# A change to a kernel

A Trainium2 kernel in Tile. Each change is traced through the code before it is run; then its result is given, and at the end why.

## The inputs

From the reference program:

~~~python
D_MODEL = 2048
BATCH = 1
SEQ = 256
DEPTH = 1
MIX_WIDTH = D_MODEL
HEAD_DIM = 128
ATTN_WIDTH = MIX_WIDTH // 2
ATTN_HEADS = ATTN_WIDTH // HEAD_DIM
POOL_WIDTH = MIX_WIDTH - ATTN_WIDTH
POOL_WINDOWS = (2, 4, 8, 16)
POOL_GROUPS = len(POOL_WINDOWS)
POOL_GROUP_WIDTH = POOL_WIDTH // POOL_GROUPS
IN_WIDTH = 3 * ATTN_WIDTH + POOL_WIDTH
MOBA_BLOCK = 256
MOBA_TOPK = 3
Q_CHUNK = 64
REL_BUCKETS = 32
REL_MAX_DIST = 1024
D_FF = 256 * ((8 * D_MODEL // 3 + 255) // 256)
CONV_WIDTH = 3
EPS = 1e-6
NEG = -1e30
kernel_name = 'hybrid_moba_pool_convffn'
_drawn_inputs = setup_inputs
def setup_inputs(seed: int = 0) -> dict:
    key = jax.random.key(seed)
    ks = jax.random.split(key, 16)
    f32 = jnp.float32
    nrm = lambda k, shape, s: jax.random.normal(k, shape, f32) * s
    return {
        'x': nrm(ks[0], (BATCH, SEQ, D_MODEL), 1.0),
        'attn_norm_g': 1.0 + nrm(ks[1], (DEPTH, D_MODEL), 0.02),
        'w_in': nrm(ks[2], (DEPTH, D_MODEL, IN_WIDTH), D_MODEL ** -0.5),
        'q_norm_g': 1.0 + nrm(ks[3], (DEPTH, HEAD_DIM), 0.02),
        'k_norm_g': 1.0 + nrm(ks[4], (DEPTH, HEAD_DIM), 0.02),
        'rel_bias': nrm(ks[5], (ATTN_HEADS, REL_BUCKETS), 0.5),
        'pool_w': nrm(ks[6], (DEPTH, POOL_GROUPS, POOL_GROUP_WIDTH, POOL_GROUP_WIDTH), POOL_GROUP_WIDTH ** -0.5),
        'pool_scale': 1.0 + nrm(ks[7], (DEPTH, POOL_WIDTH), 0.1),
        'w_out': nrm(ks[8], (DEPTH, MIX_WIDTH, D_MODEL), MIX_WIDTH ** -0.5),
        'ffn_norm_g': 1.0 + nrm(ks[9], (DEPTH, D_MODEL), 0.02),
        'w_up': nrm(ks[10], (DEPTH, D_MODEL, 2 * D_FF), D_MODEL ** -0.5),
        'conv_w': nrm(ks[11], (DEPTH, CONV_WIDTH, 2 * D_FF), CONV_WIDTH ** -0.5),
        'conv_b': nrm(ks[12], (DEPTH, 2 * D_FF), 0.01),
        'w_down': nrm(ks[13], (DEPTH, D_FF, D_MODEL), D_FF ** -0.5),
    }
def setup_inputs(seed=0):
    import zlib
    import numpy as np
    out = dict(_drawn_inputs(seed))
    spreads = {}
    factors = {'attn_norm_g': 4.403, 'q_norm_g': 8.0, 'k_norm_g': 8.0, 'ffn_norm_g': 4.177, 'conv_b': 8.0}
    for name, (base, spread) in spreads.items():
        noise = np.random.default_rng([zlib.crc32(name.encode()), seed]).standard_normal(out[name].shape)
        drawn = base * np.exp(spread * noise) if base else spread * noise
        out[name] = __import__('jax').numpy.asarray(drawn.astype(out[name].dtype))
    for name, factor in factors.items():
        out[name] = (out[name] * factor).astype(out[name].dtype)
    return out
~~~

## The kernel

This version passes the check below. Parts that the changes do not touch are left out, as marked.

~~~python
from contextlib import ExitStack
import numpy as np
import concourse.bass as bass
import concourse.tile as tile
from concourse import mybir
from concourse._compat import with_exitstack
F32 = mybir.dt.float32
F32R = mybir.dt.float32r
AF = mybir.ActivationFunctionType
OP = mybir.AluOpType
AX = mybir.AxisListType
P = 128
D = 2048
S = 256
NT = S // P
HD = 128
# ... lines 17 to 19 left out
NF = DFF // P
WINDOWS = (2, 4, 8, 16)
EPS = 1e-6
NEG = -1e30
L = 384
# ... lines 25 to 31 left out
C_FFN, C_PS, C_QG, C_KG, C_CW, C_CB = 0, 16, 24, 25, 26, 26 + 3 * 2 * NF
# ... lines 33 to 38 left out
STORED = ((0, 10, 0, 0, 0, 8), (0, 18, 0, 0, 2, 4), (0, 26, 0, 0, 4, 7), (0, 34, 0, 0, 6, 6), (0, 42, 0, 1, 0, 6), (0, 50, 0, 1, 2, 6), (1, 10, 1, 0, 0, 8), (1, 18, 1, 0, 2, 4), (1, 26, 1, 0, 4, 7), (1, 34, 1, 0, 6, 6), (1, 42, 1, 1, 0, 6), (1, 50, 1, 1, 2, 6), (2, 10, 2, 0, 0, 8), (2, 18, 2, 0, 2, 4), (2, 26, 2, 0, 4, 7), (2, 34, 2, 1, 1, 8))
HELD = (0, 4, 10)
KEPT = 12
HALVED = 2
TAIL = (10, 6)
SUMMED = {n: sorted(set(a + b)) for n, (a, b) in MIXED.items()}
OUT_MIXED = (1, 2, 4, 5)
OUT_SETS = {2: 1, 5: 1}
HEADS_MIXED = (3, 5, 6), (3, 4)
HEADS_SETS = {3: 1, 6: 1}, {3: 1, 4: 0}
HEADS_ORDER = range(0, KT, 2), (0, 2, 4, 6, 10, 8, 12, 14)
OUT_ORDER = (12, 14, 0, 2, 8, 4, 6, 10)
# ... lines 51 to 56 stand in the diff
        js = SUMMED[nq]
        wants = [("hid", 3 if g < len(js) and all(js[g] in m for m in MIXED[nq]) else 4)]
        wants += [("sx", 4)] if g < len(js) else []
        out.append([])
        for kind, n in wants:
            tag = next(t for t, (a, b) in free.items() if a + n <= b)
            out[-1].append((kind, tag, free[tag][0], n))
            free[tag][0] += n
    assert all(tag != "cl" or nq == 8 and g >= 6 for g, parts in enumerate(out) for _, tag, _, _ in parts), out
    return out
CELLS = {nq: cells(nq) for nq in MIXED}
def bucket(n):
# ... lines 69 to 74 left out
class Joined:
    def __init__(self, starts, *tiles):
        self.starts, self.tiles = starts, list(tiles)
    def __getitem__(self, i):
        ranged = isinstance(i[1], slice)
        t = sum((i[1].start if ranged else i[1]) >= k for k in self.starts) - 1
        d = self.starts[t]
        return self.tiles[t][(i[0], slice(i[1].start - d, i[1].stop - d) if ranged else i[1] - d) + tuple(i[2:])]
    def bitcast(self, dtype):
        return Joined(self.starts, *(t.bitcast(dtype) for t in self.tiles))
class Banks:
    def __init__(self, *tiles):
        self.tiles = tiles
# ... lines 88 to 90 left out
def layer(ctx: ExitStack, tc: tile.TileContext, xT, xtok, wts, par, rel_d, ident_d, icnt_d, out):
    nc = tc.nc
    ctx.enter_context(tc.manual_schedule())
    keep = ctx.enter_context(tc.tile_pool(name="keep", bufs=1))
    wpool = ctx.enter_context(tc.tile_pool(name="wpool", bufs=1))
    mm = ctx.enter_context(tc.tile_pool(name="mm", bufs=2, space=bass.MemoryType.PSUM))
    sm = ctx.enter_context(tc.tile_pool(name="sm", bufs=2, space=bass.MemoryType.PSUM))
    dram = ctx.enter_context(tc.tile_pool(name="dram", bufs=1, space=bass.MemoryType.DRAM))
    ectx = ExitStack()
    early = ectx.enter_context(tc.tile_pool(name="early", bufs=1))
    def acc(name):
        return mm.tile([P, 2, 512], F32, name=name, tag="acc")
    def aux(name):
        return mm.tile([P, 2, 512], F32, name=name, tag="aux", bufs=1)
    def small(name):
        return sm.tile([P, 512], F32, name=name, tag="small")
    def smalls(name):
        return Banks(small(name), small(name))
    pv = keep.tile([P, NPAR], F32, name="pv")
    def col(c):
        return pv[:, c:c + 1]
    raws, wparts, shift, late = {}, {}, {}, {}
    seven, stored = {}, {}
    def raw_tile():
        return wpool.tile([P, CH], F32, name="raw", tag="raw", bufs=RAWS)
    def load(c, pieces=1, j=0):
        if c not in raws:
            raws[c] = raw_tile()
        s = slice(j * CH // pieces, (j + 1) * CH // pieces)
# ... lines 120 to 134 left out
    held = {}
    def wpart(u, name):
        half = u % 2 ^ (u - u % 2 in seven)
        place = name, u // 2 % rings[name][0], half
        assert held.setdefault(place, u) == u or held[place] not in wparts
        held[place] = u
        return whole(u // 2, name)[:, half * HALF:(half + 1) * HALF]
    def raw(u):
        return raws[u // 2][:, (u % 2) * HALF:(u % 2 + 1) * HALF]
    def split_piece(u, lo, n, w=None):
# ... lines 145 to 147 left out
        w = raw(u)[:, lo:lo + n] if w is None else w
        nc.scalar.activation(wh, w, AF.Copy)
        nc.vector.tensor_tensor(wl, w, wh.bitcast(F32), op=OP.subtract)
    by_halves = {2}
    def raw_of(u):
        return raw(u - 1 if u - 1 in seven else u + 1 if u in seven else u)
    def split_high(u):
        wparts[u] = wpart(u, "wh"),
        nc.scalar.activation(wparts[u][0], raw_of(u), AF.Copy)
    def in_place(u):
        return u - u % 2 in seven and u // 2 not in stored
    def split_low(u):
        c = u // 2
        if in_place(u) or c in by_halves:
            nc.vector.tensor_tensor(wpart(u, "wl"), raw_of(u), wparts[u][0].bitcast(F32), op=OP.subtract)
# ... lines 163 to 166 left out
        else:
            nc.vector.tensor_tensor(whole(c, "wl"), raws[c], whole(c, "wh").bitcast(F32), op=OP.subtract)
# ... lines 169 to 178 left out
    def pair_sums(w, t13):
        nc.vector.tensor_tensor(t13, w[:, 512:1536], w[:, :1024], op=OP.subtract)
    def last_sums(w, t13):
        nc.vector.tensor_tensor(w[:, 1024:1536], w[:, 1024:1536], t13[:, :512], op=OP.subtract)
        nc.vector.tensor_tensor(w[:, 1536:], w[:, 1536:], w[:, 1024:1536], op=OP.subtract)
    def early_load(c):
        w = late["early"] = keep.tile([P, CH], F32, name="w", tag="cl")
        nc.sync.dma_start(w, wts[c])
    def early_sums():
        w = late["early"]
# ... lines 189 to 191 left out
    def early_store(c, part):
# ... lines 193 to 195 left out
        s = slice(0, HALF) if part == 0 else slice(HALF, 3 * HALF)
# ... lines 197 to 199 left out
    def both(parts, w, low=True):
        nc.scalar.activation(parts[0], w, AF.Copy)
        if low:
            nc.vector.tensor_tensor(parts[1], w, parts[0].bitcast(F32), op=OP.subtract)
    def only_low(parts, w):
        nc.vector.tensor_tensor(parts[1], w, parts[0].bitcast(F32), op=OP.subtract)
    def seven_high(u):
        if u // 2 in stored:
            return
        both(late["s"][seven[u]][1], raw(u + 1), low=False)
    def seven_low(u):
# ... lines 211 to 213 left out
        nc.vector.tensor_tensor(l, raw(u + 1), h.bitcast(F32), op=OP.subtract)
        release(u // 2)
    def release(c):
        raws.pop(c)
        next(loads, None)
    def tok_half(u, act, k0, ps, first, last):
        wh, wl = wparts.pop(u)
        for k in range(2):
            for n, (a, w) in enumerate(((0, wh), (1, wh), (0, wl))):
                for t in range(NT):
                    nc.tensor.matmul(ps[:, t, :], act[:, k0 + k, a, t * P:(t + 1) * P], w[:, k * 512:(k + 1) * 512],
                                     start=(first and k == 0 and n == 0), stop=(last and k == 1 and n == 2))
    def tok_tile(w, act, k, ps, first, last):
        for n, (a, i) in enumerate(((0, 0), (1, 0), (0, 1))):
            for t in range(NT):
                nc.tensor.matmul(ps[:, t, :], act[:, k, a, t * P:(t + 1) * P], w[i],
                                 start=(first and n == 0), stop=(last and n == 2))
    def feat_mm(ps, wh, wl, act, ks, first, last):
        for n, (ws, k) in enumerate(ks):
            nc.tensor.matmul(ps, wh[:, ws], act[:, k, :, :],
                             start=(first and n == 0), stop=False, skip_group_check=True)
            nc.tensor.matmul(ps[:, S:], wl[:, ws], act[:, k, 0, :], start=False,
                             stop=(last and n == len(ks) - 1), skip_group_check=True)
    def feat_sum(ps, wh, wl, act, ks, first, last):
        for n, (ws, k) in enumerate(ks):
            for i, (w, a) in enumerate(((wh, 0), (wh, 1), (wl, 0))):
                nc.tensor.matmul(ps, w[:, ws], act[:, k, a, :], start=(first and n == 0 and i == 0),
                                 stop=(last and n == len(ks) - 1 and i == 2))
    def feat_half(u, act, k0, ps, first, last):
        wh, wl = wparts.pop(u)
        for m in range(2):
            feat_mm(ps[:, m, :], wh, wl, act,
                    [(slice(k * 256 + m * P, k * 256 + (m + 1) * P), k0 + k) for k in range(4)],
# ... lines 247 to 253 left out
    def c_tiles(name, tail):
        return Joined((0, KEPT), c_head(name), c_tail(tail))
# ... lines 256 to 259 left out
    xsq = keep.tile([P, 2, 4 * S], F32, name="xsq", tag="cl"), early.tile([P, 2, 4 * S], F32, name="xsq", tag="s0")
    ident = keep.tile([P, P], F32, name="ident")
# ... lines 262 to 269 left out
    def load_xT(k0, k1):
        c = slice((k0 - 1) * S, (k1 - 1) * S) if k0 else slice(G0, W0 + 512)
        nc.sync.dma_start(xboth[:, c], xT[:, c])
    PAIRS = range(6, KT, 2)
    def x_high(k):
        nc.scalar.activation(xh[:, k, 0, :], xin(k), AF.Copy, scale=gain(k))
    def x_low(k):
        nc.vector.scalar_tensor_tensor(xh[:, k, 1, :], xin(k), gain(k),
                                       xh[:, k, 0, :].bitcast(F32), op0=OP.mult, op1=OP.subtract)
# ... lines 279 to 283 left out
    ps = small("ps_start")
# ... lines 285 to 297 left out
    nc.vector.tensor_scalar(xh[:, 0, 0, :], xin(0), gain(0), None, op0=OP.mult)
# ... lines 299 to 313 left out
    rel = early.tile([NH, 32], F32, name="rel")
    rsb = early.tile([NH, L], F32, name="rsb", tag="e", bufs=2)
    icnt = early.tile([P, 4, S], F32, name="icnt")
    band = dram.tile([NH, BAND, L], F32, name="band")
    def load_consts():
        nc.sync.dma_start(pv, par)
        nc.sync.dma_start(rel, rel_d)
        nc.sync.dma_start(ident, ident_d)
    def load_late():
        nc.sync.dma_start(icnt, icnt_d)
    def bias_rows():
        nc.gpsimd.memset(rsb, NEG)
        nc.gpsimd.tensor_copy(rsb[:, S - 16:S], rel[:, 16:])
        runs = {}
        for m in range(S - 16):
            runs.setdefault(bucket(S - 1 - m), []).append(m)
# ... lines 330 to 347 stand in the diff
    def mean_sq(dst, ps):
        nc.vector.tensor_scalar(dst, ps, 1.0 / D, EPS, op0=OP.mult, op1=OP.add)
    st = {}
    few = keep.tile([P, ROW - 16], F32, name="few")
    qs = few[:, :1]
    e1 = keep.tile([P, NT], F32, name="e1")
    r1 = keep.tile([P, NT], F32, name="r1")
    rrow = keep.tile([P, S], F32, name="rrow", tag="rrow")
    xsum = early.tile([P, S], F32, name="xsum")
    def squares(a, n0, n1):
        return xsq[a // 2][:, a % 2, n0:n1]
    def square(a):
        n = min(4 * S, G0 - 4 * a * S)
        nc.scalar.activation(squares(a, 0, n), xboth[:, 4 * a * S:4 * a * S + n], AF.Square)
        if n < 4 * S:
            nc.scalar.activation(squares(a, n, 4 * S), xin(0), AF.Square)
    def add_squares(a, b, n):
        nc.vector.tensor_tensor(squares(a, 0, n), squares(a, 0, n), b, op=OP.add)
    def stats1():
        ps = small("ps_row")
        nc.tensor.matmul(ps[:, :S], ones, xsum, start=True, stop=True)
        t = early.tile([P, S], F32, name="trow")
        mean_sq(t, ps[:, :S])
        t1 = early.tile([P, NT], F32, name="t1")
        d = early.tile([P, P], F32, name="diag")
        for h in range(NT):
            nc.vector.tensor_tensor_reduce(d, t[:, h * P:(h + 1) * P], ident, 1.0, 0.0, op0=OP.mult, op1=OP.add,
                                           accum_out=t1[:, h:h + 1])
        nc.vector.tensor_scalar(e1, t1, EPS, None, op0=OP.mult)
        rsqrt(r1, t1, NT, early, "n")
        nc.vector.tensor_scalar(qs, col(C_QG), HD ** -0.5, None, op0=OP.mult)
        st["trow"] = t
# ... lines 380 to 448 stand in the diff
        nc.gpsimd.memset(t_[:, :, :PAD], 0.0)
    def each(ps):
        return (0, 1) if isinstance(ps, Banks) else (slice(0, 2),)
    def halves_high(dst, ps):
        for m in each(ps):
            nc.scalar.activation(dst[:, m, :], ps[:, m, S:], AF.Copy)
    def halves_low(dst, ps):
        for m in each(ps):
            nc.vector.tensor_tensor(dst[:, m, :], ps[:, m, :S], dst[:, m, :], op=OP.add)
    def add_halves(dst, ps):
        halves_high(dst, ps)
        halves_low(dst, ps)
    def pool_window(ps, g):
        s = early.tile([P, 2, S], F32, name="pst", tag=("sq", "hn")[g % 2])
        eng = nc.gpsimd if g else nc.vector
        add_halves(s, ps)
        eng.tensor_tensor(pa[0][:, :, PAD:], s, rrow[:, None, :].to_broadcast([P, 2, S]), op=OP.mult)
        cur, d, i = pa[0], 1, 1
        while d < WINDOWS[g]:
            nxt = pa[i]
            eng.tensor_tensor(nxt[:, :, PAD:], cur[:, :, PAD:], cur[:, :, PAD - d:PAD + S - d], op=OP.add)
            cur, d, i = nxt, 2 * d, 3 - i
        eng.tensor_tensor(s, cur[:, :, PAD:], icnt[:, g:g + 1, :].to_broadcast([P, 2, S]), op=OP.mult)
        eng.tensor_tensor(s, s, pa[0][:, :, PAD:], op=OP.subtract)
        st["win", g] = s
    def pool_mixed(g):
        s = st.pop(("win", g))
        c = slice(8 + 2 * g, 10 + 2 * g)
        nc.scalar.activation(st["cat"][:, c, 0, :], s, AF.Copy)
        nc.vector.tensor_tensor(st["cat"][:, c, 1, :], s, st["cat"][:, c, 0, :].bitcast(F32), op=OP.subtract)
    def pool_half(u, g0):
        wh, wl = wparts.pop(u)
        cat = st["cat"]
        for i in range(2):
            g = g0 - i
            if g == 1:
                ps = [small("ps_pool")[:, :S] for m in range(2)]
            else:
                t = (aux if g == 2 else acc)("ps_pool")
                ps = [t[:, m, :S] for m in range(2)]
            for m in range(2):
                feat_sum(ps[m], wh, wl, cat,
                         [(slice((2 * i + k) * 256 + m * P, (2 * i + k) * 256 + (m + 1) * P), 8 + 2 * g + k)
                          for k in range(2)], True, True)
            st["pool", i] = ps
        for i in range(2):
            g, ps = g0 - i, st.pop(("pool", i))
            parts = [(8 + 2 * g + m, ps[m], col(C_PS + 2 * g + m)) for m in range(2)]
            for k, src, gc in parts:
                nc.scalar.activation(cat[:, k, 0, :], src, AF.Copy, scale=gc)
            for k, src, gc in parts:
                nc.vector.scalar_tensor_tensor(cat[:, k, 1, :], src, gc, cat[:, k, 0, :].bitcast(F32),
                                               op0=OP.mult, op1=OP.subtract)
# ... lines 502 to 504 left out
    def tok_block(act, ks, post, alloc=acc):
        box, runs = {}, []
        for i, k0 in enumerate(ks):
# ... lines 508 to 516 left out
    def v_blocks():
        box, runs = {}, []
        for i, tiles in enumerate(V_TILES):
            def run(u, i=i, tiles=tiles):
                if i == 0:
                    box["ps"] = [acc("ps_v") for b in range(2)][::-1]
                w = wparts.pop(u)
                for j, (k, b) in enumerate(tiles):
                    tok_tile([p[:, j * 512:(j + 1) * 512] for p in w], xh, k, box["ps"][b], k == 0, k == KT - 1)
# ... lines 526 to 529 left out
    def feat_block(act, post, alloc=acc):
        box, runs = {}, []
        for i, k0 in enumerate(XK):
# ... lines 533 to 541 left out
    def after(u, f):
        hooks.append((u, f))
# ... lines 544 to 549 left out
    def open_temps(down):
# ... lines 551 to 553 left out
        late["temps"] = late["ctx"].enter_context(tc.tile_pool(name="temps", bufs=1))
        if down:
            late["s"][1] = seven_tiles(late["temps"], 1)
    def open_heads():
        hs = keep.tile([P, 3 + len(HEADS_MIXED[0]), 1024], F32R, name="hs", tag="c")
        late["s"] = [seven_tiles(early, 0), [[hs[:, 0, :512], hs[:, 0, 512:]], [hs[:, 1, :], hs[:, 2, :]]]]
        late["sx"] = [hs[:, 3 + i, :].rearrange("p (n a t) -> p n a t", n=4, a=2)
                      for i in range(len(HEADS_MIXED[0]))]
    def open_late():
        ectx.close()
        pool = ctx.enter_context(tc.tile_pool(name="late", bufs=1))
        late["pool"] = pool
        late["x2"] = pool.tile([P, NT, D], F32, name="x2")
# ... lines 567 to 571 left out
        late["ss"] = few[:, 8:16].rearrange("p (t b) -> p t b", t=NT)
    def add_to_x2(ps, b, t, c=slice(0, 512)):
        x2 = late["x2"][:, t, b * 512:(b + 1) * 512][:, c]
        nc.vector.tensor_tensor(x2, ps[:, t, :][:, c], x2, op=OP.add)
        return x2
    def residual(ps, b):
        for t in range(NT):
            add_to_x2(ps, b, t)
            square_sum(b, t)
    def square_sum(b, t):
        sq = late["temps"].tile([P, 512], F32, name="xs", tag="y0")
        nc.scalar.activation(sq, late["x2"][:, t, b * 512:(b + 1) * 512], AF.Square,
                             accum_out=late["ss"][:, t, b:b + 1])
    def x2_T(b):
        if "h" not in late:
            late["h"] = k_tiles("x2h")
        x2, dst = late["x2"], late["h"]
        ps = (smalls if b else aux)("ps_x2T")
        for f in range(4):
            for t in range(NT):
                o = f * S + t * P
                nc.tensor.transpose(ps[:, o // 512, o % 512:o % 512 + P],
                                    x2[:, t, (4 * b + f) * P:(4 * b + f + 1) * P], ident)
        x2T = [ps[:, f // 2, f % 2 * S:(f % 2 + 1) * S] for f in range(4)]
        for f in range(4):
            k = 4 * b + f
            nc.scalar.activation(dst[:, k, 0, :], x2T[f], AF.Copy, scale=col(C_FFN + k))
        for f in range(4):
            k = 4 * b + f
            nc.vector.scalar_tensor_tensor(dst[:, k, 1, :], x2T[f], col(C_FFN + k),
                                           dst[:, k, 0, :].bitcast(F32), op0=OP.mult, op1=OP.subtract)
    def stats2():
        ms, r = few[:, 16:16 + NT], few[:, 20:20 + NT]
        nc.vector.tensor_reduce(ms, late["ss"], axis=AX.X, op=OP.add)
        mean_sq(ms, ms)
        rsqrt(r, ms, NT, None, "n2")
        late["dg"] = late["temps"].tile([P, NT, P], F32, name="dg", tag="fs", bufs=2)
        for t in range(NT):
            nc.vector.tensor_scalar(late["dg"][:, t, :], ident, r[:, t:t + 1], None, op0=OP.mult)
# ... lines 611 to 620 left out
    def row2():
        late["rrow"] = keep.tile([P, S], F32, name="rrow2", tag="rrow")
        ps = small("ps_row")
# ... lines 624 to 630 left out
    def conv(ps, f0_, which, then):
        pool = late["temps"]
        u = pool.tile([P, 2, S], F32, name="fs", tag="fs", bufs=2)
        cw = [[col(C_CW + i * 2 * NF + f0_ + m) for i in range(3)] for m in range(2)]
        made = []
        halves_high(u, ps)
        def scaled():
            halves_low(u, ps)
            nc.vector.tensor_tensor(u, u, late["rrow"][:, None, :].to_broadcast([P, 2, S]), op=OP.mult)
        def taps():
# ... lines 641 to 644 left out
            elif which:
                a = pool.tile([P, 2, S], F32, name="tap", tag="fs", bufs=2)
# ... lines 647 to 649 left out
            for m in range(2):
                nc.scalar.activation(y[:, m, :], u[:, m, :], AF.Identity, scale=cw[m][2], bias=col(C_CB + f0_ + m))
                nc.scalar.activation(a[:, m, :], u[:, m, :], AF.Copy, scale=cw[m][1])
            for m in range(2):
                nc.scalar.activation(u[:, m, :], u[:, m, :], AF.Copy, scale=cw[m][0])
            made.extend((y, a))
        def added():
            y = made[0]
            for d, a in enumerate((made[1], u), 1):
                nc.vector.tensor_tensor(y[:, :, d:], y[:, :, d:], a[:, :, :S - d], op=OP.add)
            then(y)
        later(1, scaled)
# ... lines 662 to 668 left out
    def value(ps, g, j):
# ... lines 670 to 679 left out
        def then(y):
            nc.vector.tensor_tensor(y, y, late["gate"], op=OP.mult)
# ... lines 682 to 684 left out
            later(1, lambda: nc.scalar.activation(hid[:, :, 0, :], cells, AF.Copy))
            later(2, lambda: nc.vector.tensor_tensor(hid[:, :, 1, :], cells, hid[:, :, 0, :].bitcast(F32),
                                                     op=OP.subtract))
# ... lines 688 to 691 left out
    def token_sums(y, s=None):
# ... lines 693 to 696 left out
        for n, (a, b, op) in enumerate(((a21, a22, OP.add), (s[:, 0, :], a11, OP.subtract), (a11, a21, OP.subtract),
                                        (a12, s[:, 1, :], OP.subtract))):
            eng.tensor_tensor(s[:, n, :], a, b, op=op)
    def sums_split(i, s=None, part=None):
        sx, s = late["sx"], late["sums"] if s is None else s
        if part != 1:
            nc.scalar.activation(sx[i][:, :, 0, :], s, AF.Copy)
        if part != 0:
            nc.vector.tensor_tensor(sx[i][:, :, 1, :], s, sx[i][:, :, 0, :].bitcast(F32), op=OP.subtract)
    def head_sums():
        hn, sq = early.tile([P, 2, 4, P], F32, name="s", tag="hn"), early.tile([P, 4, P], F32, name="s", tag="sq")
        late["heads"] = hn[:, 0], hn[:, 1], sq
        for j, s in zip(HEADS_MIXED[0], late["heads"]):
            for k in (2 * j, 2 * j + 1):
                nc.scalar.activation(xin(k), xin(k), AF.Copy, scale=gain(k))
            token_sums(xboth[:, (2 * j - 1) * S:(2 * j + 1) * S].rearrange("p (k n) -> p k n", n=S), s)
    def mixed_sums(k):
        cat = st["cat"].bitcast(F32)
        y = late["temps"].tile([P, 2, S], F32, name="fs", tag="fs", bufs=2)
        nc.vector.tensor_tensor(y, cat[:, k:k + 2, 0, :], cat[:, k:k + 2, 1, :], op=OP.add)
        token_sums(y)
    def triple(ps, act, w, first, last, skip=False):
        for n, (a, i) in enumerate(((0, 0), (1, 0), (0, 1))):
            nc.tensor.matmul(ps, act[a], w[i], start=(first and n == 0), stop=(last and n == 2), skip_group_check=skip)
    def down_pair(bp, nq, final, kind="down"):
        box, runs = {}, []
        mixed, sets, summed = MIXED[nq][bp], SETS[nq][bp], SUMMED[nq]
        order = ORDER[nq]
        mixer, heads = kind == "mixer", kind == "heads"
        if mixer:
            mixed, sets, summed, order = OUT_MIXED, OUT_SETS, OUT_MIXED, OUT_ORDER
        if heads:
# ... lines 729 to 733 left out
        def hid(j, h, t):
# ... lines 735 to 737 left out
            act = xh if heads else st["cat"]
            return [act[:, k + 1 - h, a, t * P:(t + 1) * P] for a in range(2)]
        def sums(i, n):
            return [late["sx"][i][:, n, a, :] for a in range(2)]
        def bank(t, b):
            return box["tok"][t][:, b, :]
        def part(w, c):
            return [p[:, 512 * c:512 * (c + 1)] for p in w]
        def banks():
            if heads and bp == 0:
                box["aux"] = acc("ps_p")
            box["tok"] = [(aux if heads and t == 0 else acc)("ps_down") for t in range(NT)]
            if heads and bp:
                st["ps"] = box["aux"] = acc("ps_p")
# ... lines 752 to 759 stand in the diff
            if h == 0:
                t13, (s1, s4) = wparts.pop(u + 1), late["s"][seven[u]]
                triple(box["p5"], sums(i, 0), part(t13, 0), first, last)
                triple(box["p7"], sums(i, 2), part(t13, 1), first, last)
                triple(box["aux"][:, 0, :], hid(j, 0, 0), s1, first, last)
                triple(box["aux"][:, 1, :], sums(i, 1), part(s4, 0), first, last)
            else:
                b2, s4 = wparts.pop(u - 1), late["s"][seven[u - 1]][1]
                triple(bank(0, 1), sums(i, 3), part(b2, 0), j == 0, False, end)
                triple(bank(0, 0), hid(j, 1, 0), part(b2, 1), j == 0, False, end)
                triple(bank(1, 0), hid(j, 1, 1), part(s4, 1), j == 0, False, end)
        def quad(u, j, h):
            w = wparts.pop(u)
# ... lines 773 to 776 left out
            passes = list(enumerate(((0, 0), (1, 0), (0, 1))))
            if heads and (fresh or closes):
                turns = [(p, t) for t in ((1, 0) if bp else (0, 1)) for p in passes]
            else:
                turns = [(p, t) for p in passes for t in range(NT)]
            for (n, (a, i)), t in turns:
                for b in range(2):
                    nc.tensor.matmul(bank(t, b), hid(j, h, t)[a], part(w, b if h == 0 else 1 - b)[i],
                                     start=(n == 0 and h == 0 and (fresh or j == normal and t == b == 1)),
                                     stop=(closes and n == 2),
                                     skip_group_check=end)
        def add_out(t, b, c, src):
            cols_ = slice((2 * bp + b) * 512 + c.start, (2 * bp + b) * 512 + c.stop)
            x2 = late["x2"][:, t, cols_]
            nc.vector.tensor_tensor(x2, src, x2, op=OP.add)
            return lambda: nc.sync.dma_start(out[:, t, cols_], x2)
        def last_quad(us, j):
            ws = [wparts.pop(u) for u in us]
            full = slice(0, 512)
            add_out(1, 1, full, bank(1, 1))
            ends = [small("ps_end")[:, :256] for _ in range(2)]
            pieces = [(t, b, full, bank(t, b), False) for t, b in ((0, 0), (0, 1), (1, 0))]
            pieces += [(1, 1, slice(256 * i, 256 * i + 256), ends[i], True) for i in range(2)]
            for t, b, c, ps, first in pieces:
                for h, w in enumerate(ws):
                    w = [p[:, c] for p in part(w, b if h == 0 else 1 - b)]
                    for n, (a, i) in enumerate(((0, 0), (1, 0), (0, 1))):
                        nc.tensor.matmul(ps, hid(j, h, t)[a], w[i], start=(first and h == 0 and n == 0),
                                         stop=(h == 1 and n == 2), skip_group_check=True)
# ... lines 806 to 809 left out
        def add_by_dma(dst, src):
            nc.gpsimd.dma_start(dst, src, accum_op=OP.add, max_dma_last_dim=HALF * 4)
        def add_part(n):
            x2 = late["x2"][:, :, 1024 * bp:1024 * (bp + 1)]
            pa_, p7 = box["aux"], box["p7"]
            if apart and n < 4:
                if n == 0:
                    box["st"] = keep.tile([P, 2, 1024], F32, name="st", tag="h")
                    s = box["st"][:, 0, :]
                    nc.scalar.activation(s[:, :512], pa_[:, 0, :], AF.Copy)
                    nc.vector.tensor_tensor(s[:, 512:], pa_[:, 1, :], s[:, :512], op=OP.add)
                    add_by_dma(x2[:, 0, :], s)
                elif n == 1:
                    s = box["st"][:, 1, :512]
                    nc.vector.tensor_tensor(s, p7, box["st"][:, 0, 512:], op=OP.add)
                    for b in range(2):
                        add_by_dma(x2[:, 1, 512 * b:512 * (b + 1)], s)
            elif n in (0, 2):
                if n and behind:
                    s = box["st"][:, 512:1024]
                else:
                    s = late["pool"].tile([P, 4, P], F32, name="s", tag="s").rearrange("p a n -> p (a n)")
                    nc.scalar.activation(s, p7 if n else pa_[:, 0, :], AF.Copy)
                nc.vector.tensor_tensor(pa_[:, 1, :], pa_[:, 1, :], s, op=OP.add)
            elif n == 1:
                nc.vector.tensor_tensor(x2[:, 0, :], pa_.rearrange("p a n -> p (a n)"), x2[:, 0, :], op=OP.add)
            elif n == 3:
                x = x2[:, 1, :].rearrange("p (b n) -> p b n", n=512)
                nc.vector.tensor_tensor(x, pa_[:, 1:2, :].to_broadcast([P, 2, 512]), x, op=OP.add)
            else:
                x, p5 = x2[:, :, 512:], box["st"][:, :512] if behind else box["p5"]
                nc.vector.tensor_tensor(x, p5[:, None, :].to_broadcast([P, 2, 512]), x, op=OP.add)
        def new_st():
            box["st"] = late["pool"].tile([P, 3072], F32, name="st", tag="s0")
        def save_parts():
            new_st()
            for i, p in enumerate((box["p5"], box["p7"])):
                nc.scalar.activation(box["st"][:, 512 * i:512 * i + 512], p, AF.Copy)
        def head_parts(n):
# ... lines 849 to 858 stand in the diff
            elif n == 1:
                k, q = box["raw"]
                nc.vector.tensor_tensor(q[:, 1, :], p5, k[:, 1, :], op=OP.add)
                nc.vector.tensor_tensor(q[:, 0, :], p5, q[:, 0, :], op=OP.add)
        def heads_end():
            for t in (1, 0) if bp else (0, 1):
                for b, raw_ in enumerate(box["raw"]):
                    nc.vector.tensor_tensor(raw_[:, t, :], bank(t, b), raw_[:, t, :], op=OP.add)
            st["k", bp], st["q", bp] = box["raw"]
        def close(u):
            if heads:
# ... lines 870 to 872 left out
            for t in range(NT):
                if mixer:
                    nc.vector.tensor_tensor(x2[:, t, :], box["tok"][t].rearrange("p b n -> p (b n)"), x2[:, t, :],
                                            op=OP.add)
                    continue
                if apart:
                    if t == 0:
                        box["st"] = keep.tile([P, 2, 1024], F32, name="st", tag="cl")
                    st_ = box["st"][:, t, :]
                else:
                    if t == 0 and not behind:
                        new_st()
                    st_ = box["st"][:, 1024 * (t + 1):1024 * (t + 2)]
                nc.scalar.activation(st_, box["tok"][t].rearrange("p b n -> p (b n)"), AF.Copy)
                add_by_dma(x2[:, t, :], st_)
            if apart:
                for t in range(NT):
# ... lines 890 to 893 left out
        apart = final and bp == 0
        behind = kind == "down" and bp == 1 and not final
        for j in range(nq):
            for h in range(2):
                at = 2 * j + h
                def run(u, j=j, h=h, at=at):
# ... lines 900 to 908 left out
                if behind and at == s_end + 1:
                    acts.append(save_parts)
                for i, n in enumerate(() if behind else range(2) if heads else (4, 0, 1) if apart else (4, 0, 1, 2, 3) if mixer else range(5)):
                    if at == s_end + 1 + (i * (rest - 1) // 5 if end else 0):
                        acts.append(lambda n=n: (head_parts if heads else add_part)(n))
                        run.adds = not end
                if at == 2 * nq - 1 and not end:
# ... lines 916 to 919 left out
        if behind:
            for n, u in enumerate((3, 4, 6, 6, 7)):
# ... lines 922 to 925 left out
    h0 = len(steps)
    after(12, open_heads)
    for i in range(len(HEADS_MIXED[0])):
        after(12 + i, lambda i=i: sums_split(i, late["heads"][i], 0))
        after(13 + i, lambda i=i: sums_split(i, late["heads"][i], 1))
    for b in range(2):
        steps += down_pair(b, 8, False, "heads")
    pool0 = len(steps)
    for g in (3, 2, 1, 0):
        steps += feat_block(lambda: xh, lambda ps, g=g: pool_window(ps, g))
        after(len(steps) + (2 if g else 0), lambda g=g: pool_mixed(g))
    assert AHEAD not in PAIRS
    for a, u in enumerate((2, 4, 7, 10)):
        after(u, lambda a=a: square(a))
    after(5, lambda: add_squares(0, squares(1, 0, 4 * S), 4 * S))
    after(8, lambda: add_squares(0, squares(2, 0, 4 * S), 4 * S))
    after(11, lambda: (add_squares(0, squares(3, 0, 4 * S), 4 * S), add_squares(0, squares(0, 2 * S, 4 * S), 2 * S),
                       nc.vector.tensor_tensor(xsum, squares(0, 0, S), squares(0, S, 2 * S), op=OP.add), head_sums()))
    after(10, load_consts)
    after(18, stats1)
# ... lines 946 to 969 stand in the diff
        if b == 0:
            steps.insert(o0 + 2, [lambda u: pool_half(u, 3)])
            steps.insert(o0 + 5, [lambda u: pool_half(u, 1)])
    after(o0 + 3, open_late)
    after(o0 + 11, lambda: x2_T(0))
    for i, j in enumerate(OUT_MIXED):
        after(o0 + 6 + 2 * i, lambda j=j: mixed_sums(OUT_ORDER[j]))
        after(o0 + 7 + 2 * i, lambda i=i: sums_split(i))
    after(len(steps) - 1, lambda: open_temps(True))
    steps += down_pair(1, 8, False, "mixer")
    f0 = len(steps)
# ... lines 981 to 983 left out
    after(f0 - 1, lambda: [square_sum(b, t) for t in range(NT) for b in (2, 3)])
# ... lines 985 to 990 left out
    for n, (g0, g1) in enumerate(THIRDS):
        nq = g1 - g0
        third.append((len(steps), nq))
        after(len(steps), lambda nq=g1 - g0: late.update(mixed=range(len(SUMMED[nq])), nq=nq))
        for g in range(g0, g1):
            one = feat_block(lambda: late["h"], lambda ps, g=g: gate(ps, g),
                             acc if g > g0 else smalls if n else aux)
            two = feat_block(lambda: late["h"], lambda ps, g=g, j=g - g0: value(ps, g, j))
            steps += one + two if g else [step for both in zip(one, two) for step in both]
# ... lines 1000 to 1008 left out
    for n, at, m, b, j, ahead in STORED:
        at += third[n][0]
        u0, nq = third[m]
        u = u0 + 8 * nq + b * 2 * nq + 2 * j
        after(at - 1, lambda: both(late["s"][0][0], late["early"][:, :512], low=False))
        after(at, early_sums)
        after(at + 2, lambda: last_sums(late["early"], late["t13"]))
        after(at + 3, lambda: both(late["s"][0][1], late["early"][:, 1024:], low=False))
        after(at + 4, lambda: only_low(late["s"][0][1], late["early"][:, 1024:]))
        after(at + 1, lambda c=u // 2: early_store(c, 0))
        after(at + 5, lambda c=u // 2: early_store(c, 1))
        after(u - ahead, lambda c=u // 2, i=SETS[nq][b].get(j, 0): load_set(c, i))
    for n, at, m, b, j, ahead in STORED:
        u0, nq = third[m]
        after(third[n][0] + at - 4, lambda c=(u0 + 8 * nq + b * 2 * nq + 2 * j) // 2: early_load(c))
# ... lines 1024 to 1031 left out
    def step(u):
# ... lines 1033 to 1035 left out
        for f in pending.pop(u, []) + acts:
# ... lines 1037 to 1063 left out
def chunks(w_in, pool_w, w_out, w_up, w_down):
# ... lines 1065 to 1068 left out
    def halves(w, c0, ks):
        both = []
        for k in ks:
            top, low = (w[i * P:(i + 1) * P, c0:c0 + 1024] for i in (k + 1, k))
            both += [top, np.concatenate([low[:, 512:], low[:, :512]], axis=1)]
        return both
    out = []
    for tiles in V_TILES:
        out.append(np.concatenate([w_in[k * P:(k + 1) * P, 2048 + 512 * b:2560 + 512 * b] for k, b in tiles], axis=1))
    for c0, ks in zip((0, 512), HEADS_ORDER):
        out += halves(np.concatenate([w_in[:, 1024 + c0:1536 + c0], w_in[:, c0:c0 + 512]], axis=1), 0, ks)
# ... lines 1080 to 1086 left out
    for g0, g1 in THIRDS:
        for g in range(g0, g1):
            one, two = feat(w_up, 256 * g), feat(w_up, DFF + 256 * g)
            out += one + two if g else [w for both in zip(one, two) for w in both]
        for c0 in range(0, D, 1024):
            out += halves(w_down, c0, [2 * (g0 + g) for g in ORDER[g1 - g0]])
    return np.stack([np.concatenate(out[i:i + 2], axis=1) for i in range(0, len(out), 2)])
def kernel(x, attn_norm_g, w_in, q_norm_g, k_norm_g, rel_bias, pool_w, pool_scale,
# ... lines 1095 to 1098 left out
    def cols(a):
        a = np.asarray(a)[0]
        return a.reshape(-1, P).T
    par = np.concatenate([cols(ffn_norm_g), cols(pool_scale), cols(q_norm_g),
                          cols(k_norm_g), cols(conv_w), cols(conv_b)], axis=1)
    icnt = np.zeros((P, 4, S), np.float32)
    for g, w in enumerate(WINDOWS):
        icnt[:, g, :] = np.float32(1.0) / np.minimum(np.arange(S) + 1, w).astype(np.float32)
    tokens = x.T.reshape(KT, P, S)
    arrays = {
        "xT": np.concatenate([*tokens[1:], cols(attn_norm_g), tokens[0], w_in[:P, 2048:2560]], axis=1),
        "xtok": x.reshape(NT, P, D).transpose(1, 0, 2),
# ... lines 1111 to 1113 left out
        "ident": np.eye(P, dtype=np.float32),
# ... lines 1115 to 1120 left out
    out = nc.dram_tensor("out", (P, NT, D), F32, kind="ExternalOutput").ap()
# ... lines 1122 to 1125 left out
~~~

## The check

Each version is built for the chip and then run in the instruction-level simulator with its race detector on. The run must end, and the outputs must be finite and agree with the reference within bounds. A version can fail by a data race, a semaphore race, a deadlock, NaN or inf, wrong values, a read of memory that it has not written, or a refusal by the build. The simulator fills memory that was never written with NaN and refuses most reads of bytes that still belong to an earlier tile. Tile gives a tile its slot at its first write; tiles of one tag take their slots in the order in which the code first writes them, while other ready work may be reordered; a deadlock over slots is found when the kernel is built. The race detector takes semaphore waits and drains, with what follows from them, as order. Queue order serves between TensorE's matmuls and transposes, except in the row-tile case below; on another engine it does not order a compute instruction's write after an earlier compute instruction's read, whatever the distance. It also counts as data races, when nothing orders them, two engines on one PSUM bank and 32-partition quadrant, reads included; two matmuls from different row tiles of one tiling mode into one bank and quadrant; and two Pool instructions in which different Q7 cores both read or both write the same 16 partitions, the cores being counted from each operand's start partition. A wait on an engine's compute instruction covers its earlier compute instructions. Most reads of SBUF or PSUM bytes last written under another tensor's name are refused, padding included.

## Change 1, to the kernel above

~~~diff
--- before.py
+++ after.py
@@ -51,6 +51,7 @@
 ORDER = {n: [js.index(j) if j in js else len(js) + j - sum(i < j for i in js) for j in range(n)]
          for n, js in SUMMED.items()}
 SUMS = 20
+NORM, HEAD = (0, 1, 2, 3), (1, 1, 2, 3, 3, 4, 5, 6, 7)
 def cells(nq):
     free, out = {"c": [0, 2 * KEPT], "sx": [0, SUMS], "cl": [0, 2 * (KT - KEPT)]}, []
     for g in range(nq):
@@ -330,18 +331,20 @@
         for b, ms in runs.items():
             nc.gpsimd.tensor_copy(rsb[:, ms[0]:ms[-1] + 1], rel[:, 31 - b:32 - b].to_broadcast([NH, len(ms)]))
         nc.gpsimd.dma_start(band, rsb[:, None, :].to_broadcast([NH, BAND, L]))
-    def bias_tile(h0):
-        t = early.tile([P, 4, S], F32, name="T", tag="T")
+    def bias_tile(b):
+        h0 = 4 * b
+        t = st["T", b] = st["place"] if b else early.tile([P, 4, S], F32, name="T", tag="T")
         for p0 in range(0, P, BAND):
             src = bass.AP(tensor=band.tensor, offset=band.offset + h0 * BAND * L + P - 1 - p0,
                           ap=[[L - 1, BAND], [BAND * L, 4], [1, S]])
             nc.gpsimd.dma_start(t[p0:p0 + BAND], src)
-        return t
     def rsqrt(dst, t, n, pool, tag):
         s = pool.tile([P, n], F32, name="rs_s", tag=tag + "_s") if pool else few[:, 24:24 + n]
         r = pool.tile([P, n], F32, name="rs_r", tag=tag + "_r") if pool else few[:, 28:28 + n]
         nc.scalar.activation(s, t, AF.Ln)
         nc.scalar.activation(r, s, AF.Exp, scale=-0.5)
+        newton(dst, s, r, t)
+    def newton(dst, s, r, t):
         nc.vector.tensor_tensor(s, r, r, op=OP.mult)
         nc.vector.scalar_tensor_tensor(s, s, -0.5, t, op0=OP.mult, op1=OP.mult)
         nc.vector.scalar_tensor_tensor(dst, s, 1.5, r, op0=OP.add, op1=OP.mult)
@@ -380,69 +383,93 @@
     v = early.tile([P, NT, NH * HD], F32, name="v")
     def v_evac(ps, b):
         nc.scalar.activation(v[:, :, b * 512:(b + 1) * 512], ps, AF.Copy)
-    def head_norm(ps):
-        sq = early.tile([P, NT * 4, HD], F32, name="sq", tag="sq")
-        psv = ps.rearrange("p t (h d) -> p (t h) d", d=HD)
-        nc.scalar.activation(sq, psv, AF.Square)
-        m = early.tile([P, NT * 4], F32, name="m", tag="m")
-        nc.vector.tensor_reduce(m, sq, axis=AX.X, op=OP.add)
-        for t in range(NT):
-            nc.vector.tensor_scalar(m[:, t * 4:t * 4 + 4], m[:, t * 4:t * 4 + 4], 1.0 / HD,
-                                    e1[:, t:t + 1], op0=OP.mult, op1=OP.add)
-        r = early.tile([P, NT * 4], F32, name="hr", tag="hr")
-        rsqrt(r, m, NT * 4, early, "h")
-        nc.vector.tensor_tensor(psv, psv, r[:, :, None].to_broadcast([P, NT * 4, HD]), op=OP.mult)
-        return psv
-    def head_T(n, gc, name, ps):
+    def head_norm(u, key):
+        box = {}
+        def view():
+            return st[key].rearrange("p t (h d) -> p (t h) d", d=HD)
+        def squared():
+            box["sq"] = early.tile([P, NT * 4, HD], F32, name="sq", tag="sq")
+            nc.scalar.activation(box["sq"], view(), AF.Square)
+        def means():
+            m = box["m"] = early.tile([P, NT * 4], F32, name="m", tag="m", bufs=2)
+            nc.vector.tensor_reduce(m, box["sq"], axis=AX.X, op=OP.add)
+            for t in range(NT):
+                nc.vector.tensor_scalar(m[:, t * 4:t * 4 + 4], m[:, t * 4:t * 4 + 4], 1.0 / HD,
+                                        e1[:, t:t + 1], op0=OP.mult, op1=OP.add)
+        def roots():
+            box["s"], box["r"] = (early.tile([P, NT * 4], F32, name=n, tag=n, bufs=2) for n in ("hs", "hr"))
+            nc.scalar.activation(box["s"], box["m"], AF.Ln)
+            nc.scalar.activation(box["r"], box["s"], AF.Exp, scale=-0.5)
+        def scaled():
+            s, r = box["s"], box["r"]
+            newton(r, s, r, box["m"])
+            nc.vector.tensor_tensor(view(), view(), r[:, :, None].to_broadcast([P, NT * 4, HD]), op=OP.mult)
+        for k, f in zip(NORM, (squared, means, roots, scaled)):
+            after(u + k, f)
+    def head_T(nm, b):
+        ps = acc("ps_T") if b else st["ps"]
+        n = st[nm, b].rearrange("p t (h d) -> p (t h) d", d=HD)
         for h in range(4):
             for t in range(NT):
                 o = h * S + t * P
                 nc.tensor.transpose(ps[:, o // 512, o % 512:o % 512 + P], n[:, t * 4 + h, :], ident)
-        dst = early.tile([P, 4, S], F32, name=name, tag=name)
-        nc.scalar.activation(dst, ps.rearrange("p a (h t) -> p (a h) t", t=S), AF.Copy, scale=gc)
-        return dst
-    hst = {}
+        st[nm + "ps", b] = ps
+    def head_T_out(nm, b):
+        dst = st[nm + "T", b] = early.tile([P, 4, S], F32, name=nm + "T", tag=nm + "T")
+        nc.scalar.activation(dst, st[nm + "ps", b].rearrange("p a (h t) -> p (a h) t", t=S), AF.Copy,
+                             scale=qs if nm == "q" else col(C_KG))
     HALVES = ((0, slice(0, P)), (1, slice(P, L)))
-    def scores(h, qT, kT, T):
-        j = h % 4
-        ps = small("ps_s")
-        for t, s in HALVES:
-            nc.tensor.matmul(ps[:, s], qT[:, j, t * P:(t + 1) * P], kT[:, j, :(t + 1) * P],
-                             start=(t == 0), stop=True, skip_group_check=True)
-        e = early.tile([P, L], F32, name="e", tag="e", bufs=2)
-        mx = early.tile([P, 4], F32, name="mx", tag="mx", bufs=2)
-        for t, s in HALVES:
-            nc.vector.tensor_tensor_reduce(e[:, s], ps[:, s], T[:, j, (1 - t) * P:], 1.0, NEG, op0=OP.add, op1=OP.max,
-                                           accum_out=mx[:, t:t + 1])
-        nc.vector.tensor_scalar(mx[:, :2], mx[:, :2], -1.0, None, op0=OP.mult)
-        for t, s in HALVES:
-            nc.scalar.activation(e[:, s], e[:, s], AF.Exp, bias=mx[:, t:t + 1], accum_out=mx[:, 2 + t:3 + t])
-        hst[h] = e, mx
-    def normalise(h):
-        e, mx = hst[h]
-        nc.vector.reciprocal(mx[:, 2:4], mx[:, 2:4])
-        for t, s in HALVES:
-            nc.scalar.activation(e[:, s], e[:, s], AF.Copy, scale=mx[:, 2 + t:3 + t])
-    def probs_T(h):
-        e = hst[h][0]
-        ps = small("ps_eT")
-        for b in range(3):
-            nc.tensor.transpose(ps[:, b * P:(b + 1) * P], e[:, b * P:(b + 1) * P], ident)
-        eT = early.tile([P, L], F32, name="eT", tag="eT", bufs=2)
-        for t, s in ((0, slice(0, S)), (1, slice(S, L))):
-            nc.scalar.activation(eT[:, s], ps[:, s], AF.Copy, scale=r1[:, t:t + 1])
-        hst[h] = eT
-    def head_out(h):
-        eT = hst.pop(h)
-        ps = aux("ps_av")[:, 0, :]
-        hs = slice(h * HD, (h + 1) * HD)
-        nc.tensor.matmul(ps[:, :S], v[:, 0, hs], eT[:, :S], start=True, stop=False, skip_group_check=True)
-        nc.tensor.matmul(ps[:, P:S], v[:, 1, hs], eT[:, S:L], start=False, stop=True, skip_group_check=True)
-        if "cat" not in st:
-            st["cat"] = c_tiles("cat", "cat")
-        cat = st["cat"]
-        nc.scalar.activation(cat[:, h, 0, :], ps[:, :S], AF.Copy)
-        nc.vector.tensor_tensor(cat[:, h, 1, :], ps[:, :S], cat[:, h, 0, :].bitcast(F32), op=OP.subtract)
+    def head(u, h):
+        b, j = h // 4, h % 4
+        box = {}
+        def scores():
+            ps = box["s"] = small("ps_s")
+            qT, kT = st["qT", b], st["kT", b]
+            for t, s in HALVES:
+                nc.tensor.matmul(ps[:, s], qT[:, j, t * P:(t + 1) * P], kT[:, j, :(t + 1) * P],
+                                 start=(t == 0), stop=True, skip_group_check=True)
+        def biased():
+            ps, T = box["s"], st["T", b]
+            e = box["e"] = early.tile([P, L], F32, name="e", tag="e", bufs=2)
+            mx = box["mx"] = early.tile([P, 4], F32, name="mx", tag="mx", bufs=2)
+            for t, s in HALVES:
+                nc.vector.tensor_tensor_reduce(e[:, s], ps[:, s], T[:, j, (1 - t) * P:], 1.0, NEG, op0=OP.add,
+                                               op1=OP.max, accum_out=mx[:, t:t + 1])
+            nc.vector.tensor_scalar(mx[:, :2], mx[:, :2], -1.0, None, op0=OP.mult)
+        def powers():
+            e, mx = box["e"], box["mx"]
+            for t, s in HALVES:
+                nc.scalar.activation(e[:, s], e[:, s], AF.Exp, bias=mx[:, t:t + 1], accum_out=mx[:, 2 + t:3 + t])
+        def normalise():
+            e, mx = box["e"], box["mx"]
+            nc.vector.reciprocal(mx[:, 2:4], mx[:, 2:4])
+            for t, s in HALVES:
+                nc.vector.tensor_scalar(e[:, s], e[:, s], mx[:, 2 + t:3 + t], None, op0=OP.mult)
+        def probs_T():
+            e = box["e"]
+            ps = box["eT"] = small("ps_eT")
+            for i in range(3):
+                nc.tensor.transpose(ps[:, i * P:(i + 1) * P], e[:, i * P:(i + 1) * P], ident)
+        def turned():
+            ps, eT = box["eT"], early.tile([P, L], F32, name="eT", tag="eT", bufs=2)
+            for t, s in ((0, slice(0, S)), (1, slice(S, L))):
+                nc.scalar.activation(eT[:, s], ps[:, s], AF.Copy, scale=r1[:, t:t + 1])
+            box["eT"] = eT
+        def mixed_values():
+            if h == 0:
+                st["av"] = aux("ps_av")
+            eT, ps, hs = box["eT"], st["av"][:, h % 2, :], slice(h * HD, (h + 1) * HD)
+            nc.tensor.matmul(ps[:, :S], v[:, 0, hs], eT[:, :S], start=True, stop=False, skip_group_check=True)
+            nc.tensor.matmul(ps[:, P:S], v[:, 1, hs], eT[:, S:L], start=False, stop=True, skip_group_check=True)
+        def high():
+            if "cat" not in st:
+                st["cat"] = c_tiles("cat", "cat")
+            nc.scalar.activation(st["cat"][:, h, 0, :], st["av"][:, h % 2, :S], AF.Copy)
+        def low():
+            nc.vector.tensor_tensor(st["cat"][:, h, 1, :], st["av"][:, h % 2, :S],
+                                    st["cat"][:, h, 0, :].bitcast(F32), op=OP.subtract)
+        for k, f in zip((0, *HEAD), (scores, biased, powers, normalise, probs_T, turned, mixed_values, high, low)):
+            after(u + k, f)
     PAD = 16
     pa = [early.tile([P, 2, PAD + S], F32, name=f"pa{i}") for i in range(3)]
     for t_ in pa:
@@ -752,8 +779,8 @@
         def quad_sums(u, j, h):
             first, last, i = j == mixed[0], j == mixed[-1], summed.index(j)
             if first and h == 0:
-                if "aux" not in box:
-                    box["aux"] = (acc if heads else aux)("ps_p")
+                if not heads:
+                    box["aux"] = aux("ps_p")
                 box["p5"], box["p7"] = small("ps_p5"), small("ps_p7")
             if j == 0 and h == 0:
                 banks()
@@ -849,10 +876,11 @@
             pa_, p5, p7 = box["aux"], box["p5"], box["p7"]
             if n == 0:
                 if bp:
-                    r = early.tile([P, 2, NT, 512], F32, name="kqraw", tag="s0")
-                    box["raw"] = k, q = r[:, 0], r[:, 1]
+                    r = early.tile([P, 3, NT, 512], F32, name="kqraw", tag="s0")
+                    box["raw"], st["place"] = (r[:, 0], r[:, 1]), r[:, 2].rearrange("p t (h n) -> p (t h) n", n=S)
                 else:
-                    box["raw"] = k, q = [early.tile([P, NT, 512], F32, name=t + "raw", tag=t + "T") for t in "kq"]
+                    box["raw"] = [early.tile([P, NT, 512], F32, name=t + "raw", tag=t + "T") for t in "kq"]
+                k, q = box["raw"]
                 nc.scalar.activation(k[:, 0, :], pa_[:, 0, :], AF.Copy)
                 nc.vector.tensor_tensor(q[:, 0, :], pa_[:, 1, :], k[:, 0, :], op=OP.add)
                 nc.vector.tensor_tensor(k[:, 1, :], p7, q[:, 0, :], op=OP.add)
@@ -946,24 +974,17 @@
     after(44, lambda: rsqrt(rrow, st["trow"], S, early, "w"))
     after(15, load_late)
     after(24, bias_rows)
-    after(28, lambda: st.__setitem__(("T", 0), bias_tile(0)))
-    def heads_T(nm, b):
-        st[nm + "T", b] = head_T(st[nm, b], qs if nm == "q" else col(C_KG), nm + "T", acc("ps_T") if b else st["ps"])
+    after(28, lambda: bias_tile(0))
+    e0 = h0 + 15
     for b in range(2):
-        e = h0 + 16 * b + 15
-        kT, qT, at, apart = ((11, 12, 13, 2), (3, 4, 5, 2))[b]
-        for nm, n in zip("kq", ((6, 8), (1, 2))[b]):
-            after(e + n, lambda nm=nm, b=b: st.__setitem__((nm, b), head_norm(st[nm, b])))
-        after(e + kT, lambda b=b: heads_T("k", b))
-        after(e + qT, lambda b=b: heads_T("q", b))
-        for j in range(4):
-            h, u = 4 * b + j, e + at + apart * j
-            after(u, lambda h=h, b=b: scores(h, st["qT", b], st["kT", b], st["T", b]))
-            after(u + 1, lambda h=h: normalise(h))
-            after(u + 3, lambda h=h: probs_T(h))
-            after(u + 5, lambda h=h: head_out(h))
-        if b == 0:
-            after(e + at + 3 * apart + 1, lambda: st.__setitem__(("T", 1), bias_tile(4)))
+        e = e0 + 16 * b
+        for nm, n, at in zip("kq", ((6, 8), (1, 2))[b], ((13, 14), (5, 6))[b]):
+            head_norm(e + n, (nm, b))
+            after(e + at, lambda nm=nm, b=b: head_T(nm, b))
+            after(e + at + 1, lambda nm=nm, b=b: head_T_out(nm, b))
+    for h, u in enumerate((15, 17, 19, 21, 23, 25, 26, 28)):
+        head(e0 + u, h)
+    after(e0 + 14, lambda: bias_tile(1))
     o0 = len(steps)
     for b in range(2):
         steps += tok_block(lambda: st["cat"], OK, lambda ps, b=b: residual(ps, b), smalls if b else acc)
~~~

### Trace

1. The diff, in order.
   - `NORM`, `HEAD`: new offset tuples.
   - `bias_tile(b)`: stores `st["T", b]`. For b = 1 it fills `st["place"]` instead of a second tag "T" tile.
   - `rsqrt`: its three Vector instructions move to `newton`.
   - `head_norm`: four hooks; tags "sq" (one buffer), "m", "hs", "hr" (two each).
   - `head_T` / `head_T_out`: transposes and evacuation now one step apart; PSUM `st["ps"]` or `acc`; tags "kT", "qT".
   - `head`: nine hooks per head. Normalising moves to VectorE, and one `aux` tile `st["av"]` serves all heads.
   - `quad_sums`: the heads no longer allocate `box["aux"]` here.
   - `head_parts`: "kqraw" grows from [P,2,NT,512] to [P,3,NT,512], tag "s0".
   - Schedule: `e0 = h0 + 15`; heads start at e0 + 15,17,19,21,23,25,26,28; `bias_tile(1)` at e0 + 14.

2. Tuple lengths. `(0, *HEAD)` has ten entries against nine functions, and `zip` drops the last 7. The offsets are scores 0, biased 1, powers 1, normalise 2, probs_T 3, turned 3, mixed_values 4, high 5, low 6. Each producer comes earlier, or earlier in the same step by registration. Nothing is skipped.

3. Step numbers. The heads take h0 to h0+31, the pool blocks h0+32 to h0+47 if `XK` has four entries (KT = 16, four k a block), and o0 = h0+48. The hook dispatcher prints `for f in pending.pop(u, []) + acts`. How `pending` is filled is left out; equal-step hooks are taken in registration order.

4. `newton(r, s, r, box["m"])` has dst equal to r. The last instruction is `(s + 1.5) * r` into r over the same access pattern, elementwise and aligned; s was finished from r before that. Values match the old `rsqrt`.

5. Norm timing, b = 0. k hooks run at h0+21..24, q at h0+23..26. `st["k", 0]` comes from `heads_end` at about h0+15. For b = 1, k runs at h0+32..35 and q at h0+33..36. At h0+33 both k's `means` (reads "sq") and q's `squared` (rewrites its single slot) run. `head_norm(e + n, (nm, b))` registers all of k first, so the read precedes the new tile.

6. Does q's transpose overwrite k's result in the shared `st["ps"]`? k transposes at h0+28. At h0+29 k's `head_T_out` is registered before q's `head_T`, so the ScalarE read is recorded first and Tile holds TensorE for it. q leaves at h0+30. The same tile was `box["aux"]` of the second heads pair. The old code transposed into it at h0+26, so its sums had to be read before then; h0+28 is later.

7. "kT"/"qT" slots, one buffer each. kraw's last reads are the transposes at h0+28, and kT is written at h0+29; qraw likewise at h0+29/h0+30. Head 0 scores at h0+30, after `head_T_out("q", 0)` in registration. Head 3 scores at h0+36; kT for b = 1 is written at h0+37 and qT at h0+38. Head 4 scores at e0+23 = h0+38, registered after that write. No reader is overtaken.

8. `acc`, two slots. Can three tiles be live at h0+36, when pool block g = 2 and `ps_T` for k both start? Block g = 3 must be evacuated first. `pool_mixed(0)` is hooked at `len(steps)`, the step right after its block, and pops `("win", 0)` from `st`. A block's `post` therefore runs by its last step, and g = 3 has left by h0+35. At h0+37 k's evacuation precedes q's `acc`; q leaves at h0+38, before g = 1 at h0+40. No circular wait.

9. `quad_sums`. For heads, `banks()` sets `box["aux"] = acc("ps_p")` in both pairs at j = 0. The mixed sets (3,5,6) and (3,4) start at j = 3, so the old allocation was never reached for heads. Other kinds reach `first and h == 0` once per pair and allocate as before.

10. `aux`, one buffer. `st["av"]` is first written at e0+19 = h0+34, after the second heads pair closes at h0+31. It stays live until head 7's `low` at e0+34 = h0+49 = o0+1. The next user is `pool_half(u, 3)`, which takes `aux` for g = 2 at o0+2. One step to spare, in the right order.

11. The two banks of `st["av"]`. [P,2,512] F32 gives one 2 KiB bank per h % 2. Head 4 `low` at e0+29, head 6 matmul at e0+30; head 5 `low` at e0+31, head 7 matmul at e0+32. The Trainium skill confines `first_mm`'s clearing to the output's bank and quadrants, so neighbours stay intact. `low` reads the `cat` that `high` wrote, so ScalarE and VectorE do not meet in a bank.

12. "small", "e", "eT", all two deep. Densest point e0+26: head 4 `probs_T` and `turned`, head 5 `biased`, head 6 `scores`, in registration order. Each third tile finds an earlier one already read. "e": head 4's ends at 26 and head 6's begins at 27; head 5's ends at 28 and head 7's begins at 29.

13. `place`. `r[:, 2]` is [P,2,512], regrouped to [P,4,256], contiguous. The DMA pieces write it under the kqraw tile, and head 4 reads it at h0+39. `head_parts(0)` has set `st["place"]` by h0+26, by step 6; `bias_tile(1)` runs at h0+29. Last read at head 7's `biased`, h0+44, before `ectx.close()` at o0+3 = h0+51. Other users of tag "s0" in `early` may stand in `seven_tiles`, whose lines are left out.

14. `cat`. First made at h0+35 by head 0's `high`; first pool use is `pool_mixed(3)` at h0+38. Head 7 finishes at o0+1, where formerly it finished before o0. `OK` is left out. The blocks before the two `pool_half` insertions sit at o0, o0+1, o0+3, o0+4, and heads 6 and 7 in either later place follow the writes. A first block on k = 6 would read too early; ascending order would not.

15. Operands. `nc.vector.tensor_scalar` on SBUF e with a [P,1] F32 scalar is legal; reciprocal to multiply on VectorE is a tracked dependency. Transposes and evacuation keep their old shapes.

16. Space. The "kqraw" tile grows from 8 to 12 KiB, plus about 64 bytes of small tiles. The total cannot be formed from the printed lines.

17. Forecast: no fault follows from the printed lines. The riskiest new access is the long hold on `aux`, closed by `steps.insert(o0 + 2, ...)` coming after head 7's `low` at o0+1. Remaining doubt, in order: the 4 KiB by which the "kqraw" tile grows, then the unseen `OK` order.

Verdict before the run: it passes the check (chance of passing: 77 in 100).

### Result

The version passed the check.

## Why change 1 passed

A near version deadlocked:

~~~text
DeadlockException: Deadlock detected!
Tile ps_pool_1746 (needed by I-1747, InstMatmult from kernel.py::241) is waiting for a slot of tag 'aux' of pool 'mm' (bufs=1); all of that tag's slots are held by ps_av_1209.
Tile raw_1795 (needed by I-1796, InstDMACopy from kernel.py::129) is waiting for a slot of tag 'raw' (without tag= or offset=, a tile's tag is its name) of pool 'wpool' (bufs=4); all of that tag's slots are held by raw_1570, raw_1633, raw_1694, raw_1731.
If the tiles on a line above must be live at the same time, raise bufs= for their tag or give some of them another tag.
  line 1143, in kernel: with tile.TileContext(nc) as tc:
~~~

From that version to this one:

~~~diff
--- before.py
+++ after.py
@@ -983,5 +983,5 @@
             after(e + at, lambda nm=nm, b=b: head_T(nm, b))
             after(e + at + 1, lambda nm=nm, b=b: head_T_out(nm, b))
-    for h, u in enumerate((15, 17, 19, 21, 23, 25, 27, 29)):
+    for h, u in enumerate((15, 17, 19, 21, 23, 25, 26, 28)):
         head(e0 + u, h)
     after(e0 + 14, lambda: bias_tile(1))
~~~

The tightest place is the single `aux` slot. `aux` allocates with `bufs=1`, `st["av"]` takes that slot at head 0's `mixed_values` and keeps it until head 7's `low`. The next taker is `pool_half(u, 3)`, whose g = 2 tile is `(aux if g == 2 else acc)("ps_pool")`, inserted at o0 + 2.

With head 7 at e0 + 28, `low` falls at e0 + 34 = h0 + 49 = o0 + 1, taking o0 = h0 + 48 (four steps a pool block; `XK` is left out). The read of `ps_av` is issued before the new tile's first write.

The near version starts heads 6 and 7 one step later: 27 and 29. Head 7's `low` then lands at e0 + 35 = o0 + 2, the pool step itself. Its message says `ps_pool_1746` waits for tag 'aux', "held by ps_av_1209". Likely that step's matmuls are issued before its hooks, so the slot waits for a read that comes later in the code; the dispatch order is left out. The `raw` line is likely a consequence.

The rule is from the message and the code: where, as here, `tc.manual_schedule()` fixes the order, a one-slot tag's old tile must not have its last read behind work that waits for the next tile's first write. The line that keeps it is `enumerate((15, 17, 19, 21, 23, 25, 26, 28))`. Tile found the near deadlock while building, so nothing reached a chip.

The trace in hindsight. Step 10 decided it: it named `st["av"]`, the one `aux` slot, head 7's `low` at o0+1 and the taker at o0+2. Its "One step to spare" is false: the gap is one step, but the spare is zero, since the near version, one step later, deadlocked. The remaining counts recompute where their lines are printed. Steps 3, 8 and 14 rested on left-out lines (`XK`, `OK`, the dispatch), step 9 on the left-out lines of `quad`, and the number of step 13's "DMA pieces" on `BAND`, whose value is left out. The pass settles step 16's space doubt and, in the simulator, step 14's order of `OK`.

To carry over. When a change keeps one tile of a `bufs=1` tag live across a staggered schedule, count the step of its last read against the step of the next tile's first write; landing in the same step can already deadlock.
